# A change to a kernel

A Trainium2 kernel in Tile. Each change is traced through the code before it is run; then its result is given, and at the end why.

## The inputs

From the reference program:

~~~python
D_MODEL = 1024
BATCH = 1
SEQ = 2048
DEPTH = 1
DEC_BATCH = 8
DEC_SEQ = 8
PAST_LEN = 16384
PAGE_SIZE = 128
HEAD_DIM = 64
D_A = D_MODEL // 2
N_HEADS_A = D_A // HEAD_DIM
LORA_W = 64
LORA_A = 64
LORA_G = 128
D_SHIFT = 3 * D_A + LORA_W + LORA_A + LORA_G
D_POOL = D_MODEL - D_A
POOL_WINDOWS = (2, 4, 8, 16)
N_POOL_GROUPS = len(POOL_WINDOWS)
POOL_GD = D_POOL // N_POOL_GROUPS
POOL_BUF = max(POOL_WINDOWS) - 1
D_IN = D_SHIFT + D_POOL + 2 * D_MODEL
D_FF = 4 * D_MODEL
RMS_EPS = 1e-6
GN_EPS = HEAD_DIM * 1e-5
L2_EPS = 1e-12
kernel_name = 'rwkv7_multiscale_pool_gated_hybrid_step'
_drawn_inputs = setup_inputs
def setup_inputs(seed: int = 0) -> dict:
    key = jax.random.key(seed)
    ks = jax.random.split(key, 32)
    def nrm(k, shape, scale):
        return jax.random.normal(k, shape, jnp.float32) * scale
    L = DEPTH
    return {
        'x_prompt': nrm(ks[0], (BATCH, SEQ, D_MODEL), 1.0),
        'x_sample': nrm(ks[1], (DEC_BATCH, DEC_SEQ, D_MODEL), 1.0),
        'state_shift': nrm(ks[2], (L, DEC_BATCH, D_SHIFT), 1.0),
        'state_pool': nrm(ks[3], (L, DEC_BATCH, POOL_BUF, D_POOL), 1.0),
        'state_wkv': nrm(ks[4], (L, DEC_BATCH, N_HEADS_A, HEAD_DIM, HEAD_DIM), 0.3),
        'norm1_g': 1.0 + nrm(ks[5], (L, D_MODEL), 0.05),
        'w_in': nrm(ks[6], (L, D_MODEL, D_IN), D_MODEL ** -0.5),
        'mu_shift': jax.random.uniform(ks[7], (L, D_SHIFT), jnp.float32, 0.1, 0.9),
        'decay0': -1.0 + nrm(ks[8], (L, D_A), 0.5),
        'w_decay2': nrm(ks[9], (L, LORA_W, D_A), 0.1 * LORA_W ** -0.5),
        'a0': nrm(ks[10], (L, D_A), 0.1),
        'w_a2': nrm(ks[11], (L, LORA_A, D_A), 0.5 * LORA_A ** -0.5),
        'w_g2': nrm(ks[12], (L, LORA_G, D_A), LORA_G ** -0.5),
        'k_k': 0.85 + nrm(ks[13], (L, D_A), 0.05),
        'k_a': 1.0 + nrm(ks[14], (L, D_A), 0.05),
        'r_k': nrm(ks[15], (L, N_HEADS_A, HEAD_DIM), 0.1),
        'ln_x_g': 1.0 + nrm(ks[16], (L, D_A), 0.05),
        'ln_x_b': nrm(ks[17], (L, D_A), 0.02),
        'w_a_up': nrm(ks[18], (L, D_A, D_MODEL), D_A ** -0.5),
        'w_pool': nrm(ks[19], (L, N_POOL_GROUPS, POOL_GD, POOL_GD), POOL_GD ** -0.5),
        'pool_scale': 1.0 + nrm(ks[20], (L, D_POOL), 0.1),
        'w_b_up': nrm(ks[21], (L, D_POOL, D_MODEL), D_POOL ** -0.5),
        'w_o': nrm(ks[22], (L, D_MODEL, D_MODEL), D_MODEL ** -0.5),
        'norm2_g': 1.0 + nrm(ks[23], (L, D_MODEL), 0.05),
        'w_ff1': nrm(ks[24], (L, D_MODEL, D_FF), D_MODEL ** -0.5),
        'w_ff2': nrm(ks[25], (L, D_FF, D_MODEL), D_FF ** -0.5),
        'final_norm_g': 1.0 + nrm(ks[26], (D_MODEL,), 0.05),
    }
def setup_inputs(seed=0):
    import zlib
    import numpy as np
    out = dict(_drawn_inputs(seed))
    spreads = {}
    factors = {'w_decay2': 4.561, 'k_k': 3.491, 'ln_x_g': 4.096, 'ln_x_b': 8.0}
    for name, (base, spread) in spreads.items():
        noise = np.random.default_rng([zlib.crc32(name.encode()), seed]).standard_normal(out[name].shape)
        drawn = base * np.exp(spread * noise) if base else spread * noise
        out[name] = __import__('jax').numpy.asarray(drawn.astype(out[name].dtype))
    for name, factor in factors.items():
        out[name] = (out[name] * factor).astype(out[name].dtype)
    return out
~~~

## The kernel

This version passes the check below. Parts that the changes do not touch are left out, as marked.

~~~python
from contextlib import ExitStack
import numpy as np
import concourse.bacc as bacc
import concourse.bass as bass
import concourse.tile as tile
from concourse import mybir
from concourse._compat import with_exitstack
from concourse.bass_utils import run_bass_kernel_spmd
from concourse.masks import make_identity
F32 = mybir.dt.float32
F32R = mybir.dt.float32r
AF = mybir.ActivationFunctionType
ALU = mybir.AluOpType
AX = mybir.AxisListType
PSUM = bass.MemoryType.PSUM
DRAM = bass.MemoryType.DRAM
P = 128
PRIO = 300
BPRIO = 3000
NB = 448
STRETCH = 1.15
LAT = (48.0, 3.91, 4.6, 3.36, 1.7, 1.47, 2.01, 2.0, 5.75, 8.0, 2.02, 2.5)
ORDER = "A0 A1 A2 M0 A3 F0 M1 A4 F1 M2 F2 M3 F3 M4 F4"
HD = 64
NH = 8
NPAIR = 4
DA = 512
DM = 1024
DSH = 1792
DP = 512
C = 64
RMS_EPS = 1e-6
GN_EPS = HD * 1e-5
L2SQ = 1e-24
NEGE = -0.5 * float(np.exp(np.float64(-0.5)))
WINDOWS = (2, 4, 8, 16)
PB = 15
NAMES = ["x_prompt", "x_sample", "state_shift", "state_pool", "state_wkv", "norm1_g", "w_in", "mu_shift",
         "decay0", "w_decay2", "a0", "w_a2", "w_g2", "k_k", "k_a", "r_k", "ln_x_g", "ln_x_b", "w_a_up",
         "w_pool", "pool_scale", "w_b_up", "w_o", "norm2_g", "w_ff1", "w_ff2", "final_norm_g"]
def _blocks(tp, ts, cap, sample_at):
# ... lines 42 to 44 left out
    sizes[sb] -= ts
    spare, i = sum(sizes) - tp, 0
    while spare > 0:
        at = (0, nb - 1)[i % 2] if nb > 1 and i < 2 else i % nb
        sizes[at] -= C
        spare -= C
        i += 1
    blocks, o = [], 0
    for i, n in enumerate(sizes):
        blocks.append((o, n, ts if i == sb else 0))
        o += n
    return blocks
@with_exitstack
def hybrid_step(ctx: ExitStack, tc: tile.TileContext, a: dict, outs: list):
    nc = tc.nc
    TP = a["x_prompt"].shape[0]
    NS, LS = a["x_sample"].shape[0], a["x_sample"].shape[1]
    TS = NS * LS
    DFF = a["w_ff1"].shape[1]
    y_prompt, y_sample, o_pshift, o_ppool, o_pwkv, o_sshift, o_spool, o_swkv = outs
    xs_flat = a["x_sample"].rearrange("s t d -> (s t) d")
    ys_flat = y_sample.rearrange("s t d -> (s t) d")
    blocks = _blocks(TP, TS, NB, -2)
    SB = [i for i, x in enumerate(blocks) if x[2]][0]
    V, S, G, D = nc.vector, nc.scalar, nc.gpsimd, nc.sync
    cp = ctx.enter_context(tc.tile_pool(name="cp", bufs=1))
    dr = ctx.enter_context(tc.tile_pool(name="dr", bufs=1, space=DRAM))
    wp = ctx.enter_context(tc.tile_pool(name="wp", bufs=3))
    op_ = ctx.enter_context(tc.tile_pool(name="op", bufs=4))
    sp = ctx.enter_context(tc.tile_pool(name="sp", bufs=4))
    kp = ctx.enter_context(tc.tile_pool(name="kp", bufs=1))
    kw = ctx.enter_context(tc.tile_pool(name="kw", bufs=1))
    pp = ctx.enter_context(tc.tile_pool(name="pp", bufs=2, space=PSUM))
    def mm_ps(name):
        return pp.tile([P, 512], F32, tag="mm", name=name, bufs=4)
    def wk_ps(name):
        return pp.tile([P, 512], F32, tag="wk", name=name, bufs=3)
    ch_ps = wk_ps
    def st(nm):
        return sp.tile([P, 512], F32, tag="st", name=nm, bufs=5)
    def ft(nm):
        return sp.tile([P, NB], F32, tag="ft", name=nm, bufs=4)
    def pre_t(nm):
        return st(nm)
    def xrow(nm):
        return sp.tile([P, DM], F32, tag="xrow", name=nm, bufs=2)
    def pair_of(nm):
        out = []
        for h in "hl":
            t = [op_.tile([P, n, NB], F32R, tag=f"o{h}{n}", name=f"{nm}{h}{n}", bufs=2) for n in (4, 3, 1)]
            out.append(([x[:, i] for x in t for i in range(x.shape[1])], t[0]))
        return out
    ident = cp.tile([P, P], F32, name="ident")
    make_identity(nc, ident)
    mhalf = cp.tile([P, 1], F32, name="mhalf")
    G.memset(mhalf, -0.5)
    xinit = cp.tile([P, 16, 8], F32, name="xinit")
# ... lines 102 to 107 left out
    means = cp.tile([P, P], F32, name="means")
    G.memset(means, 1.0 / DM)
    class TensorOrder:
        def __init__(self):
            self.now, self.prev = 0.0, None
        def issue(self, ins, cost):
            if self.prev is not None:
                tc.add_manual_dep(ins.ins, self.prev.name,
                                  mybir.DependencyInfo(mybir.DependencyClass.NoSync, mybir.DependencyReason.DATA),
                                  reason="tensor engine order")
            self.prev = ins.ins
            self.now += cost
        def matmul(self, out, lhsT, rhs, start, stop):
            n = int(np.prod(rhs.shape[1:]))
            cost = max(4 * n / 2400.0, 0.03) if rhs.dtype == F32 else n / 2400.0 + 0.0135
            self.issue(nc.tensor.matmul(out, lhsT, rhs, start=start, stop=stop), cost)
        def transpose(self, out, in_, eye):
            self.issue(nc.tensor.transpose(out, in_, eye), 0.11)
    T = TensorOrder()
    split = {}
    def load_unit(parts, shape, name):
        key = name.split("_", 1)[1] + name[:2]
        hi = wp.tile([P, 1024], F32R, tag="whi", name=name + "h")
        lo = wp.tile([P, 1024], F32R, tag="wlo", name=name + "l")
        used = sum(src.shape[1] * src.shape[2] for src in parts)
        both = [(hi, "h"), (lo, "l")]
        if key in split:
            for (t, x), d in zip(both, split[key]):
                G.dma_start(out=t[:, :used], in_=d)
        else:
            raw, o = wp.tile([P, 1024], F32, tag="raw", name=name + "r", bufs=2), 0
            for src in parts:
                k, n = src.shape[1], src.shape[2]
                D.dma_start(out=raw[:, o:o + k * n].rearrange("p (k n) -> p k n", k=k), in_=src)
                o += k * n
            S.copy(hi[:, :used], raw[:, :used])
            V.tensor_tensor(lo[:, :used], raw[:, :used], hi[:, :used], op=ALU.subtract)
            split[key] = [dr.tile([P, used], F32, name=f"wd{name}{x}") for _, x in both]
            for (t, x), d in zip(both, split[key]):
                D.dma_start(out=d, in_=t[:, :used].bitcast(F32))
        r = lambda t: t[:, :used].rearrange("p (k n) -> p k n", n=shape[1])
        return r(hi), r(lo)
    def row_scale(xt, sz, name, rs=None):
        ss = kp.tile([P, 2], F32, tag="ss", name=name + "ss", bufs=4)
        junk = pre_t(name + "j")
        for h in range(2):
            S.activation(junk[:sz, :512], xt[:sz, h * 512:h * 512 + 512], AF.Square, accum_out=ss[:sz, h:h + 1])
        if rs is None:
            rs = kp.tile([P, 1], F32, tag="rs", name=name + "rs", bufs=4)
        V.tensor_tensor(rs[:sz], ss[:sz, 0:1], ss[:sz, 1:2], op=ALU.add)
        V.tensor_scalar(rs[:sz], rs[:sz], 1.0 / DM, RMS_EPS, op0=ALU.mult, op1=ALU.add)
        T.scaled = G.tensor_tensor(rs[:sz], rs[:sz], mhalf[:sz], op=ALU.pow)
        return rs
    def diagonals(col, tiles, name):
        dg = st(name).rearrange("p (j t) -> p j t", t=P)
        for j, (o, sz, kind, src) in enumerate(tiles):
            V.tensor_scalar(dg[:sz, j, :sz], ident[:sz, :sz], col[:sz, j:j + 1], float(DM), op0=ALU.mult, op1=ALU.mult)
        return dg
    def rows_of(dg, tiles, dst, name):
        ps = mm_ps(name)
        end = 0
        for j, (o, sz, kind, src) in enumerate(tiles):
            T.matmul(ps[:, o:o + sz], means[:sz], dg[:sz, j, :sz], start=True, stop=True)
            end = o + sz
        S.copy(dst[:, :end], ps[:, :end])
    def put_half(xt, o, sz, gc, hl, q, xd, name):
        pv = mm_ps(f"{name}tp{q}").rearrange("p (k t) -> p k t", k=4)[:, :, :sz]
# ... lines 175 to 181 left out
        for j in range(4):
            V.scalar_tensor_tensor(ll[j], pv[:, j], g[j], hh[j], op0=ALU.mult, op1=ALU.subtract)
        xc = st(f"{name}c{q}").rearrange("p (k t) -> p k t", k=4)[:, :, :sz]
        S.copy(xc, pv)
        D.dma_start(out=xd[q * 512:(q + 1) * 512, o:o + sz].rearrange("(k p) t -> p k t", p=P), in_=xc)
    zd, vd, gd, pd, yd, xd = [], [], [], [], [], []
    for b, (g0, n, s) in enumerate(blocks):
        zd.append(dr.tile([1280, n + s], F32, name=f"zd{b}"))
        vd.append(dr.tile([1 + n, DA], F32, name=f"vd{b}"))
        gd.append(dr.tile([2 * DM, n + s], F32, name=f"gd{b}"))
        pd.append(dr.tile([DP, n + s], F32, name=f"pd{b}"))
        yd.append(dr.tile([n + s, DA], F32, name=f"yd{b}"))
        xd.append(dr.tile([DM, n + s], F32, name=f"xd{b}"))
    vsd = dr.tile([NS, LS + 1, DA], F32, name="vsd")
    def segs(g, n):
        out = []
        for b, (g0, m, _) in enumerate(blocks):
            lo, hi = max(g, g0), min(g + n, g0 + m)
            if lo < hi:
                out.append((b, lo - g0, hi - lo, lo - g))
        return out
    def tok_tiles(b):
        g0, n, s = blocks[b]
        tl = [(o, min(P, n - o), "p", g0 + o) for o in range(0, n, P)]
        if s:
            tl.append((n, s, "s", 0))
        return tl
    def x_rows(xt, tile_):
        o, sz, kind, src = tile_
        D.dma_start(out=xt[:sz], in_=(a["x_prompt"][src:src + sz] if kind == "p" else xs_flat[src:src + sz]))
# ... lines 212 to 217 left out
    g1c = kp.tile([P, 8], F32, name="g1c")
    D.dma_start(out=g1c, in_=a["norm1_g"].rearrange("(k p) -> p k", p=P))
    hs_of, r1_of, rrow = {}, {}, {}
    def h_jobs(b):
        held = {}
        hs_of[b] = None
        def prep(j, t):
            if hs_of[b] is None:
                hs_of[b] = pair_of(f"h{b}")
                r1_of[b] = kp.tile([P, 5], F32, tag="r1", name=f"r1_{b}", bufs=2)
            if b:
                held[j] = xrow(f"x{b}_{t[0]}")
            else:
                if j == 0:
                    held["all"] = op_.tile([P, 8, NB], F32, tag="acc", name="xfirst", bufs=1).rearrange("p k t -> p (k t)")
                held[j] = held["all"][:, j * DM:(j + 1) * DM]
            x_rows(held[j], t)
        def scale(j, t):
            row_scale(held[j], t[1], f"n1_{b}_{t[0]}", r1_of[b][:, j:j + 1])
        def put(j, t, q):
            put_half(held[j], t[0], t[1], g1c, hs_of[b], q, xd[b], f"n1_{b}_{t[0]}")
            if q and b:
                scale(j, t)
        tiles = tok_tiles(b)
# ... lines 242 to 246 left out
    def h_rows(b, first_diagonals=None):
        rrow[b] = op_.tile([P, NB], F32, tag="rsx", name=f"rs1_{b}", bufs=2)
        rows_of(first_diagonals or diagonals(r1_of[b], tok_tiles(b), f"r1d{b}"), tok_tiles(b), rrow[b], f"r1r{b}")
    def staggered(tiles, prep, put):
        out = []
        for j, t in enumerate(tiles):
            out.append(lambda j=j, t=t: prep(j, t))
            if j:
                out += [lambda j=j - 1, t=tiles[j - 1], q=q: put(j, t, q) for q in range(2)]
        j = len(tiles) - 1
        return out + [lambda t=tiles[j], q=q: put(j, t, q) for q in range(2)]
# ... lines 258 to 263 left out
    carry = kp.tile([P, 10], F32, name="carry")
    G.memset(carry, 0.0)
    ucarry = kp.tile([P, 4, PB], F32, name="ucarry")
    G.memset(ucarry, 0.0)
    mu = kp.tile([P, 14], F32, name="mu")
    G.dma_start(out=mu, in_=a["mu_shift"].rearrange("(t p) -> p t", p=P))
    omu = kp.tile([P, 14], F32, name="omu")
    V.tensor_scalar(omu, mu, -1.0, 1.0, op0=ALU.mult, op1=ALU.add)
    muv = kp.tile([P, NPAIR, HD], F32, name="muv")
    lng = kp.tile([P, NPAIR, HD], F32, name="lng")
    lnb = kp.tile([P, NPAIR, HD], F32, name="lnb")
# ... lines 275 to 278 left out
    pscale = kp.tile([P, 4], F32, name="pscale")
    G.dma_start(out=pscale, in_=a["pool_scale"].rearrange("(t p) -> p t", p=P))
    nkk = kp.tile([P, 4], F32, name="nkk")
    G.dma_start(out=nkk, in_=a["k_k"].rearrange("(t p) -> p t", p=P))
    V.tensor_scalar(nkk, nkk, -1.0, None, op0=ALU.mult)
    hka = kp.tile([P, 4], F32, name="hka")
    G.dma_start(out=hka, in_=a["k_a"].rearrange("(t p) -> p t", p=P))
    V.tensor_scalar(hka, hka, 0.5, None, op0=ALU.mult)
    ohka = kp.tile([P, 4], F32, name="ohka")
    V.tensor_scalar(ohka, hka, -1.0, 1.0, op0=ALU.mult, op1=ALU.add)
    rkc = kp.tile([P, NPAIR], F32, name="rkc")
    for e in range(2):
        G.dma_start(out=rkc[e * 64:e * 64 + 64], in_=a["r_k"].rearrange("(q e) j -> e j q", e=2)[e])
    smask = kp.tile([P, P], F32, name="smask")
    G.memset(smask, 1.0)
    G.memset(smask.rearrange("p (c t) -> p c t", t=C)[:, :, 0:1], 0.0)
    smaskS = kp.tile([P, C], F32, name="smaskS")
    G.memset(smaskS, 1.0)
    G.memset(smaskS.rearrange("p (c t) -> p c t", t=LS)[:, :, 0:1], 0.0)
    maskA = kp.tile([P, 2, C], F32, name="maskA")
    maskS = kp.tile([P, 2, C], F32, name="maskS")
    for m in (maskA, maskS):
        G.memset(m[0:64], 1.0)
        G.affine_select(out=m[0:64, 0], in_=m[0:64, 0], compare_op=ALU.is_gt, fill=0.0, base=0,
                        pattern=[[1, C]], channel_multiplier=-1)
        G.affine_select(out=m[0:64, 1], in_=m[0:64, 1], compare_op=ALU.is_ge, fill=0.0, base=0,
                        pattern=[[1, C]], channel_multiplier=-1)
    for q in range(2):
        mv = maskS[0:64, q].rearrange("p (a b) -> p a b", b=LS)
        G.affine_select(out=mv, in_=mv, compare_op=ALU.is_ge, fill=0.0, base=0,
                        pattern=[[-LS, NS], [0, LS]], channel_multiplier=1)
        G.affine_select(out=mv, in_=mv, compare_op=ALU.is_ge, fill=0.0, base=LS - 1,
                        pattern=[[LS, NS], [0, LS]], channel_multiplier=-1)
    rowm = kp.tile([P, NS], F32, name="rowm")
    G.memset(rowm[0:64], 1.0)
    G.affine_select(out=rowm[0:64], in_=rowm[0:64], compare_op=ALU.is_ge, fill=0.0, base=0,
                    pattern=[[-LS, NS]], channel_multiplier=1)
    G.affine_select(out=rowm[0:64], in_=rowm[0:64], compare_op=ALU.is_ge, fill=0.0, base=LS - 1,
                    pattern=[[LS, NS]], channel_multiplier=-1)
    for m in (maskA, maskS, rowm):
        G.dma_start(out=m[64:128], in_=m[0:64])
    selw = kp.tile([P, 2, NPAIR, 16], F32, name="selw")
# ... lines 321 to 326 left out
    selr = kp.tile([16, 2, 2, NPAIR], F32, name="selr")
    G.memset(selr, 1.0)
    for lo in range(2):
        G.affine_select(out=selr, in_=selr, compare_op=ALU.is_ge, fill=0.0, base=0,
                        pattern=[[(1, -1)[lo], 2], [(8, -8)[lo], 2], [(2, -2)[lo], NPAIR]],
                        channel_multiplier=(-1, 1)[lo])
    icnt = kp.tile([P, NPAIR, 16], F32, name="icnt")
# ... lines 334 to 336 left out
    sst = kp.tile([P, 10, NS], F32, name="sst")
    shs = kp.tile([P, 10, NS], F32, name="shs")
    spt = kp.tile([P, 4, NS, PB], F32, name="spt")
    smap = {0: 0, 1: 1, 2: 2, 3: 3, 4: 4, 5: 5, 6: 6, 7: 7, 12: 8, 13: 9}
    for e in range(2):
        G.dma_start(out=vsd[:, 0, e * 256:(e + 1) * 256].rearrange("s (q i) -> s q i", i=HD),
                    in_=a["state_shift"][:, 2 * DA:3 * DA].rearrange("s (q e i) -> e s q i", e=2, i=HD)[e])
    G.dma_start(out=o_spool[:, 0:PB - LS, :], in_=a["state_pool"][:, LS:PB, :])
    zrow = st("zrow")
    G.memset(zrow[0:1, :DA], 0.0)
    G.dma_start(out=vd[0][0:1, :], in_=zrow[0:1, :DA])
    consts.close()
    g2c = kp.tile([P, 8], F32, name="g2c")
    G.dma_start(out=g2c, in_=a["norm2_g"].rearrange("(k p) -> p k", p=P))
# ... lines 351 to 353 left out
    def wkv_done(b):
        g0, n, s = blocks[b]
        return done["p"] * P >= g0 + n and (done["s"] or not s)
    jobs = []
    def tick(n=1):
        while n and jobs:
            cond, fn = jobs[0]
            if cond is not None and not cond():
                return
            jobs.pop(0)
            fn()
            n -= 1
    def flush():
        while jobs:
            cond, fn = jobs[0]
            while cond is not None and not cond():
                yield "blocked"
            jobs.pop(0)
            fn()
            yield
    def add_jobs(fns, cond=None):
        jobs.extend((cond, f) for f in fns)
    def gemm(ps, triples):
        for i, (w, x) in enumerate(triples):
            T.matmul(ps, w, x, start=(i == 0), stop=(i == len(triples) - 1))
            yield
    def products(wu, x, ks, n, o=0):
        wh, wl = wu
        hi, lo = x
        w = lambda t, k: t[:, k, :]
        col = lambda t, k: t[0][k][:, o:o + n]
        return [p for k in ks for p in ((w(wh, k), col(hi, k)), (w(wl, k), col(hi, k)), (w(wh, k), col(lo, k)))]
    def col_tile(b, hs, m, evac):
        g0, n, s = blocks[b]
        wu = (pre.pop(m, None) if b == 0 else None) or load_unit([w_in[:, :, m * P:(m + 1) * P]], (8, P), f"wi{b}_{m}")
        ps = mm_ps(f"pi{b}_{m}")
        yield from gemm(ps[:, :n + s], products(wu, hs, range(8), n + s))
        if b not in rrow:
            h_rows(b, None if b else dg0)
        evac(n + s, ps)
    def scaled_out(b, dst, ps):
        sz = dst.shape[1]
        with tc.high_priority(offset=PRIO):
            V.tensor_tensor(dst, ps[:, :sz], rrow[b][:, :sz], op=ALU.mult)
    def gate_tile(b, hs, m):
        g0, n, s = blocks[b]
        gt = st(f"gt{b}_{m}")
        yield from col_tile(b, hs, m, lambda sz, ps: scaled_out(b, gt[:, :sz], ps))
        S.activation(gt[:, :n + s], gt[:, :n + s], AF.Tanh, scale=0.5)
        D.dma_start(out=gd[b][(m - 18) * P:(m - 17) * P, :], in_=gt[:, :n + s])
    def lerp_tile(b, hs, m):
        g0, n, s = blocks[b]
        nt = n + s
        ci = smap[m]
        raw = st(f"zr{b}_{m}")
        zs = st(f"zs{b}_{m}")
        V.tensor_copy(raw[:, 0:1], carry[:, ci:ci + 1])
        def evac(sz, ps):
            scaled_out(b, raw[:, 1:1 + sz], ps)
            S.activation(zs[:, :sz], raw[:, 1:1 + sz], AF.Copy, scale=omu[:, m:m + 1])
# ... lines 414 to 416 left out
        if s:
            zp = sp.tile([P, NS, LS], F32, tag="zp", name=f"zp{b}_{m}", bufs=1)
# ... lines 419 to 424 left out
        D.dma_start(out=zd[b][ci * P:(ci + 1) * P, :], in_=zs[:, :nt])
    def values(b, hs):
        g0, n, s = blocks[b]
        tiles = tok_tiles(b)
# ... lines 429 to 441 left out
        for j, (o, sz, kind, src) in enumerate(tiles):
# ... lines 443 to 461 left out
    def pool_tile(b, hs, gi):
        g0, n, s = blocks[b]
        nt = n + s
        win = WINDOWS[gi]
        wpool = st(f"wpl{b}_{gi}")[:, :P]
        D.dma_start(out=wpool, in_=a["w_pool"][gi])
# ... lines 468 to 471 left out
        with tc.high_priority(offset=PRIO):
# ... lines 473 to 489 left out
            if s:
                E = LS + PB
# ... lines 492 to 507 left out
        return pt, us, wpool
    def pool_mix(b, gi, pt, us, wpool):
        g0, n, s = blocks[b]
        nt = n + s
# ... lines 512 to 521 left out
        D.dma_start(out=pd[b][gi * P:(gi + 1) * P, :], in_=p2[:, :nt])
# ... lines 523 to 543 left out
    def stage_A(b):
        hs = hs_of.pop(b)
        for i, m in enumerate((12, 13, 0, 1, 2, 3, 4, 5, 6, 7)):
            if i > 2:
# ... lines 548 to 551 left out
        for i, m in enumerate(range(18, 34)):
            tick()
            if i % 2 == 0 and i < 8:
                pt = yield from pool_tile(b, hs, i // 2)
                tick()
            yield from gate_tile(b, hs, m)
            if i % 2 and i < 8:
                pool_mix(b, i // 2, *pt)
        yield from flush()
    us_of = {}
    def u_jobs(b):
        held = {}
        def load(j, t):
            if j == 0:
                us_of[b] = pair_of(f"u{b}")
            o, sz, kind, src = t
            yt = pre_t(f"yin{b}_{o}")
            wg2 = st(f"wg{b}_{o}")
            D.dma_start(out=wg2, in_=a["w_g2"])
            lt = st(f"lin{b}_{o}")[:, :P]
            for e in range(2):
                D.dma_start(out=yt[:sz].rearrange("t (q e i) -> e t q i", e=2, i=HD)[e],
                            in_=yd[b][o:o + sz, e * 256:(e + 1) * 256].rearrange("t (q i) -> t q i", i=HD))
            D.dma_start(out=lt[:, :sz], in_=zd[b][1152:1280, o:o + sz])
            S.activation(lt[:, :sz], lt[:, :sz], AF.Tanh, scale=0.5)
            V.tensor_scalar(lt[:, :sz], lt[:, :sz], 0.5, 0.5, op0=ALU.mult, op1=ALU.add)
            held[j] = yt, lt, wg2
        def put(j, t):
            o, sz, kind, src = t
            yt, lt, wg2 = held.pop(j)
            k4 = lambda x: x[:, :512].rearrange("p (k t) -> p k t", k=4)[:, :, :sz]
            pg = k4(mm_ps(f"gT{b}_{o}"))
            for k in range(4):
                T.matmul(pg[:, k], wg2[:, k * P:(k + 1) * P], lt[:, :sz], start=True, stop=True)
            gs = k4(pre_t(f"gs{b}_{o}"))
            S.copy(gs, pg)
            ps = k4(mm_ps(f"yT{b}_{o}"))
            for k in range(4):
                T.transpose(ps[:, k], yt[:sz, k * P:(k + 1) * P], ident[:sz, :sz])
            V.tensor_tensor(gs, ps, gs, op=ALU.mult)
            uh, ul = us_of[b][0][1], us_of[b][1][1]
            S.copy(uh[:, :, o:o + sz], gs)
            V.tensor_tensor(ul[:, :, o:o + sz], gs, uh[:, :, o:o + sz], op=ALU.subtract)
        def pooled(k):
            g0, n, s = blocks[b]
            pt = ft(f"pin{b}_{k}")
            D.dma_start(out=pt[:, :n + s], in_=pd[b][k * P:(k + 1) * P, :])
            uh, ul = us_of[b][0][0][4 + k], us_of[b][1][0][4 + k]
            S.copy(uh[:, :n + s], pt[:, :n + s])
            V.tensor_tensor(ul[:, :n + s], pt[:, :n + s], uh[:, :n + s], op=ALU.subtract)
        out = []
        for j, t in enumerate(tok_tiles(b)):
            out += [lambda j=j, t=t: load(j, t), lambda k=j: pooled(k) if k < 4 else None, lambda j=j, t=t: put(j, t)]
        return out + [lambda k=k: pooled(k) for k in range(len(tok_tiles(b)), 4)]
    acc_of, ns_of, rs_of = {}, {}, {}
    def x_jobs(b):
        def load():
            nt = blocks[b][1] + blocks[b][2]
            acc_of[b] = op_.tile([P, 8, NB], F32, tag="acc", name=f"acc{b}", bufs=1)
            D.dma_start(out=acc_of[b][:, :, :nt], in_=xd[b].rearrange("(k p) t -> p k t", p=P))
        return [lambda: None, load]
    def norm_part(b, m):
        nt = blocks[b][1] + blocks[b][2]
        if m == 0:
            ns_of[b] = pair_of(f"n{b}")
            rs_of[b] = op_.tile([P, NB], F32, tag="rsx", name=f"rsc{b}", bufs=2)
        x, g, sums = acc_of[b][:, m, :nt], g2c[:, m:m + 1], rs_of[b][:, :nt]
        hh, ll = [ns_of[b][i][0][m][:, :nt] for i in range(2)]
        S.activation(hh, x, AF.Copy, scale=g)
        V.scalar_tensor_tensor(ll, x, g, hh, op0=ALU.mult, op1=ALU.subtract)
        if m == 0:
            S.activation(sums, x, AF.Square)
        else:
            sq = ft(f"sq{b}_{m}")[:, :nt]
            S.activation(sq, x, AF.Square)
            V.tensor_tensor(sums, sums, sq, op=ALU.add)
    rt_of = {}
    def norm_scale(b, part):
        tiles = tok_tiles(b)
        if part == 0:
            ps = mm_ps(f"ms{b}")
            for j, (o, sz, kind, src) in enumerate(tiles):
                T.matmul(ps[:sz, j:j + 1], rs_of[b][:, o:o + sz], means[:, 0:1], start=True, stop=True)
            rt = rt_of[b] = kp.tile([P, 5], F32, tag="r1", name=f"rt{b}", bufs=2)
            for j, (o, sz, kind, src) in enumerate(tiles):
                V.tensor_scalar(rt[:sz, j:j + 1], ps[:sz, j:j + 1], RMS_EPS, None, op0=ALU.add)
                G.tensor_tensor(rt[:sz, j:j + 1], rt[:sz, j:j + 1], mhalf[:sz], op=ALU.pow)
        else:
            rows_of(diagonals(rt_of.pop(b), tiles, f"md{b}"), tiles, rs_of[b], f"mr{b}")
    def stage_M(b, after, direct):
        g0, n, s = blocks[b]
        nt = n + s
        us = us_of.pop(b)
# ... lines 645 to 676 left out
    def back_jobs(b):
        return [lambda m=m: norm_part(b, m) for m in range(8)] + [lambda: norm_scale(b, 0)] + 6 * [lambda: None] + [lambda: norm_scale(b, 1)]
    def stage_F(b, u_next, direct):
        g0, n, s = blocks[b]
        nt = n + s
# ... lines 682 to 684 left out
        for g in range(DFF // 512):
            gh, gl, late = [], [], []
            def square(f, ps):
                rl = ft(f"rl{b}_{g}_{f}")
                V.scalar_tensor_tensor(rl[:, :nt], ps[:, :nt], 0.0, rs, op0=ALU.max, op1=ALU.mult)
                S.activation(rl[:, :nt], rl[:, :nt], AF.Square)
                gh.append(op_.tile([P, NB], F32R, tag="gh", name=f"gh{b}_{g}_{f}", bufs=4))
                gl.append(op_.tile([P, NB], F32R, tag="gl", name=f"gl{b}_{g}_{f}", bufs=4))
                S.copy(gh[f][:, :nt], rl[:, :nt])
                V.tensor_tensor(gl[f][:, :nt], rl[:, :nt], gh[f][:, :nt], op=ALU.subtract)
# ... lines 695 to 735 left out
    def out_jobs(b):
        def turn(t, held):
            o, sz, kind, src = t
            held.append(xrow(f"xo{b}_{o}"))
            for h in range(2):
                held.append(st(f"gf{b}_{o}_{h}"))
                D.dma_start(out=held[-1], in_=a["final_norm_g"][h * 512:(h + 1) * 512].unsqueeze(0).to_broadcast([P, 512]))
            acc = acc_of[b]
            for h in range(2):
                ps = mm_ps(f"xo{b}_{o}r{h}")
                for j in range(4):
                    T.transpose(ps[:sz, j * P:(j + 1) * P], acc[:, 4 * h + j, o:o + sz], ident)
                S.copy(held[0][:sz, h * 512:(h + 1) * 512], ps[:sz])
        def put(t, held):
            o, sz, kind, src = t
            xt = held[0]
            rs = row_scale(xt, sz, f"nf{b}_{o}")
            for h in range(2):
                c = slice(h * 512, (h + 1) * 512)
                V.scalar_tensor_tensor(xt[:sz, c], xt[:sz, c], rs[:sz, 0:1], held[1 + h][:sz], op0=ALU.mult, op1=ALU.mult)
            D.dma_start(out=y_prompt[src:src + sz] if kind == "p" else ys_flat[src:src + sz], in_=xt[:sz])
# ... lines 757 to 790 left out
    def t5(nm):
        return kw.tile([P, NPAIR, P], F32, tag="t5", name=nm, bufs=8)
    xt_fix = kw.tile([P, 2, NPAIR, C], F32, name="xtf")
    G.memset(xt_fix, 0.0)
    b0_fix = kw.tile([P, 2, NPAIR, 32], F32, name="b0f")
    G.memset(b0_fix, 0.0)
    dx_fix = []
    for i in range(2):
        t = dr.tile([32, 32, 32], F32, name=f"dxf{i}")
        G.dma_start(out=t.rearrange("s (a x) t -> (s a) (x t)", a=4), in_=b0_fix.rearrange("p c q t -> p (c q t)"))
        dx_fix.append(t)
    sstate = {"S": kw.tile([P, NPAIR, HD], F32, tag="spk", name="spk_init", bufs=2)}
    G.memset(sstate["S"], 0.0)
    def wkv_sub(t0, nch, idx, sample):
        TT = nch * C
        nm = f"k{idx}"
        L = LS if sample else C
        ns = TT // L
        def t5v(n2):
            t = t5(nm + n2)
            return t[:, :, :TT]
        zr = t5v("zr")
        zk = t5v("zk")
        lwa = kw.tile([65, 2, P], F32, tag="lw", name=nm + "lw")[:, :, :TT]
        lw, la = lwa[:, 0], lwa[:, 1]
        pieces = [(SB, blocks[SB][1], TT, 0)] if sample else segs(t0, TT)
        for ib, lo, ln, off in pieces:
# ... lines 818 to 832 left out
        S.activation(td, psd, AF.Tanh, scale=0.5)
# ... lines 834 to 837 left out
        S.activation(ta, psa, AF.Tanh, scale=0.5)
        yield 2.0
        V.tensor_scalar(td, td, 1.0, None, op0=ALU.add)
# ... lines 841 to 843 left out
        Pt = kw.tile([P, NPAIR, 2 * (C + 8)], F32, tag="Pt", name=nm + "Pt")
        Pt = Pt[:, :, :ns * (L + 1)].rearrange("p q (c t) -> p q c t", t=L + 1)
# ... lines 846 to 849 left out
        pc = kw.tile([P, NPAIR, NS], F32, tag="pc", name=nm + "pc", bufs=3)[:, :, :ns].unsqueeze(3)
        G.tensor_copy(pc, Pt[:, :, :, L:L + 1])
        Pi = t5v("Pi")
        S.activation(Pi, cs, AF.Exp, scale=-NEGE)
# ... lines 854 to 856 left out
        V.tensor_tensor(kkn, zk, nkk.unsqueeze(2).to_broadcast([P, NPAIR, TT]), op=ALU.mult)
# ... lines 858 to 860 left out
        V.tensor_tensor(k2, k2, zk, op=ALU.mult)
        V.scalar_tensor_tensor(ta, ta, 1.0, kkn, op0=ALU.add, op1=ALU.mult)
# ... lines 863 to 866 left out
        V.tensor_tensor(rk, zr, k2, op=ALU.mult)
        yield 4.0
        pnb = wk_ps(nm + "pnb")
        for i, src in enumerate((sq, rk)):
            for q in range(4):
                T.matmul(pnb[0:16, :TT], selw[:, i, q], src[:, q], start=(i == 0 and q == 0), stop=(i == 1 and q == 3))
        nbs = kw.tile([16, P], F32, tag="nbs", name=nm + "nbs")[:, :TT]
# ... lines 874 to 879 left out
        dv = kw.tile([P, 2, NPAIR], F32, tag="dv", name=nm + "dv", bufs=3)[:, :nch]
        V.tensor_scalar(dv, pnt[:, :, 0], L2SQ, -2.0, op0=ALU.max, op1=ALU.mult)
        V.reciprocal(dv, dv)
        bon = kw.tile([P, NH], F32, tag="bon", name=nm + "bon", bufs=3)[:, :4 * nch]
        V.tensor_copy(bon.rearrange("p (c q) -> p c q", q=4), pnt[:, :, 1])
        yield "next"
        WE = kw.tile([P, 2, NPAIR, P], F32, tag="WE", name=nm + "WE")
        WO = kw.tile([P, 2, NPAIR, P], F32, tag="WO", name=nm + "WO")
        BK = kw.tile([P, 2, NPAIR, P], F32, tag="BK", name=nm + "BK")
        LM = kw.tile([P, 2, NPAIR, P], F32, tag="LM", name=nm + "LM")
        E, O = slice(0, 64), slice(64, 128)
# ... lines 891 to 908 left out
        vt = kw.tile([P, 2, NPAIR, HD], F32, tag="vt", name=nm + "vt")[:, :nch]
# ... lines 910 to 922 left out
        V.tensor_tensor(qi(vq), qi(vq), qi(vt), op=ALU.subtract)
        V.tensor_tensor(qi(vq), qi(vq), cb(muv), op=ALU.mult)
        yield 2.0
        V.tensor_tensor(qi(vt), qi(vt), qi(vq), op=ALU.add)
        pair = [kw.tile([P, 2, NPAIR, HD], F32, tag=tag, name=nm + tag) for tag in ("sve", "svo")]
        svs = [[t[:, c] for t in pair] for c in range(nch)]
        D.dma_start(out=pair[0][64:128, :nch], in_=vt[0:64])
        D.dma_start(out=pair[1][0:64, :nch], in_=vt[64:128])
        bkT = []
        for c in range(nch):
            mask = (maskS if sample else maskA).rearrange("p a b -> p (a b)")
            yield LAT[11]
            bkT.append(t5(f"{nm}bkT{c}"))
            halves = ((E, O, WE), (O, E, WO))
            pgs = [wk_ps(f"{nm}pg{c}{e}").rearrange("p (q t) -> p q t", q=4) for e in range(2)]
            for q in range(4):
                for pg, (rs, ro, W) in zip(pgs, halves):
                    T.matmul(pg[:, q], BK[rs, c, q], W[rs, c, q], start=True, stop=True)
            pt = ch_ps(f"{nm}pt{c}").rearrange("p (q t) -> p q t", q=4)
            for q in range(4):
                T.transpose(pt[:, q], BK[:, c, q], ident)
            S.copy(bkT[c], pt)
            mb = mask.unsqueeze(1).to_broadcast([P, 4, P])
            for pg, (rs, ro, W) in zip(pgs, halves):
                V.tensor_tensor(LM[rs, c], pg[rs], mb[rs], op=ALU.mult)
                V.tensor_tensor(W[ro, c], pg[ro], mb[ro], op=ALU.mult)
            V.tensor_tensor(LM[:, c, :, 0:C], LM[:, c, :, 0:C], dv[:, c].unsqueeze(2).to_broadcast([P, NPAIR, C]),
                            op=ALU.mult)
        Np = kw.tile([P, 16, 16], F32, tag="Np", name=nm + "Np")
        npb = 16 * nch
        dn = dr.tile([32, 32, 32], F32, tag="dn", name=nm + "dn", bufs=2)
# ... lines 954 to 959 left out
            D.dma_start(out=dn[x * 4 * nch:(x + 1) * 4 * nch].rearrange("x s t -> s x t"),
                        in_=LM[r0:r0 + 32, :nch, :, k * 32:k * 32 + 32].rearrange("s c q t -> s (c q) t"))
        half = [(h, g, slice(h * 16, h * 16 + 16), (g * 2 + h) * 32) for g in range(2) for h in range(2)]
        for h, g, hs, r0 in half:
            D.dma_start(out=Np[r0:r0 + npb], in_=dn[:npb, hs, hs])
        yield "next"
        Xp = kw.tile([P, 16, 8], F32, tag="Xp", name=nm + "Xp")
        tm = kw.tile([P, 16, 8], F32, tag="tm", name=nm + "tm")
        with tc.high_priority(offset=BPRIO):
            V.memset(Np.rearrange("p s t -> p (s t)")[:, 0:256:17], 1.0)
            V.tensor_copy(Xp, xinit)
            for i in range(14, -1, -1):
                V.tensor_tensor(tm[:, i:, :], Xp[:, i:, :], Np[:, i, i:].unsqueeze(2).to_broadcast([P, 16 - i, 8]),
# ... lines 973 to 977 left out
        X2 = kw.tile([P, 2, NPAIR, 32], F32, tag="X2", name=nm + "X2")
        XB = kw.tile([P, 2, NPAIR, 32], F32, tag="XB", name=nm + "XB")
        B1 = XB
        B0 = b0_fix
        XT = xt_fix
        D.dma_start(out=X2[:, :nch].rearrange("p c q t -> p (c q t)"),
                    in_=dx[:, :npb].rearrange("s (x y) t -> x s (y t)", x=4))
        xf = lambda t: t[:, :nch].rearrange("p c q t -> p (c q t)")
        V.transpose(xf(XB), xf(X2))
        yield "solved"
        blk = lambda t: t[:, :256].rearrange("p (c q t) -> p c q t", c=2, q=4)
        p3 = blk(ch_ps(nm + "p3"))
        probs = [(c, q, x * 32, (x % 2) * 32) for c in range(nch) for q in range(4) for x in range(4)]
        for c, q, r0, k0 in probs:
            r = slice(r0, r0 + 32)
            T.matmul(p3[r, c, q, 0:16], LM[r, c, q, k0:k0 + 32], XB[r, c, q, 0:16], start=True, stop=True)
        S.copy(B0[:, :nch, :, 0:16], p3[:, :nch, :, 0:16])
        yield LAT[1]
        p4 = blk(ch_ps(nm + "p4"))
        for c, q, r0, k0 in probs:
# ... lines 998 to 1001 left out
        for x in range(4):
            S.copy(XT[x * 32:x * 32 + 32, :nch, :, (x % 2) * 32:(x % 2) * 32 + 32], X2[x * 32:x * 32 + 32, :nch])
        yield LAT[2]
        p1 = blk(ch_ps(nm + "p1"))
        quads = [(c, q, slice(e * 64, e * 64 + 32), slice(e * 64 + 32, e * 64 + 64))
# ... lines 1007 to 1009 left out
        for e in range(2):
            y = slice(e * 64 + 32, e * 64 + 64)
            S.copy(B1[y, :nch], p1[y, :nch])
        yield LAT[3]
        p2 = blk(ch_ps(nm + "p2"))
        for c, q, x, y in quads:
            T.matmul(p2[x, c, q], B1[y, c, q], X2[y, c, q], start=True, stop=True)
        for e in range(2):
            x = slice(e * 64, e * 64 + 32)
            S.copy(XT[x, :nch, :, 32:64], p2[x, :nch])
        yield "next"
        py = pp.tile([P, 2, NPAIR, HD], F32, tag="py", name=nm + "py", bufs=1)[:, :nch]
        def heads_of(c):
            SE, SO = svs[c]
            return ((0, slice(0, 64), slice(64, 128), WE, SE), (1, slice(64, 128), slice(0, 64), WO, SO))
        def chain_in(c):
            heads = heads_of(c)
            pr = ch_ps(f"{nm}pr{c}")[:, :256].rearrange("p (q i) -> p q i", q=4)
            for q in range(4):
                for e, rs, ro, W, sx in heads:
                    T.matmul(pr[rs, q], W[:, c, q, 0:C], sx[:, q], start=True, stop=True)
            for q in range(4):
                for e, rs, ro, W, sx in heads:
                    T.matmul(py[rs, c, q], W[:, c, q, C:P], sx[:, q], start=(c == 0 and q == 0), stop=False)
            rsb = kw.tile([P, NPAIR, HD], F32, tag="rsb", name=f"{nm}rsb{c}")
            S.copy(rsb, pr)
            return rsb
# ... lines 1037 to 1043 left out
        for c in (() if sample else range(nch)):
# ... lines 1045 to 1063 left out
            PC = pc[:, :, c].to_broadcast([P, NPAIR, HD])
            spk = kw.tile([P, NPAIR, HD], F32, tag="spk", name=f"{nm}spk{c}", bufs=2)
            V.tensor_tensor(spk, pe, sstate["S"], op=ALU.add)
# ... lines 1067 to 1074 left out
        W = ng * HD
        sm = kw.tile([P, NH], F32, tag="sm", name=nm + "sm", bufs=2)[:, :ng]
# ... lines 1077 to 1081 left out
        V.tensor_reduce(sm, pyh, axis=AX.X, op=ALU.add)
        G.tensor_scalar(sm, sm, -1.0 / HD, None, op0=ALU.mult)
        yc = f8("yc", t5)
        V.tensor_tensor(h8(yc), pyh, bc(sm), op=ALU.add)
# ... lines 1086 to 1088 left out
        V.tensor_reduce(sm, h8(yq), axis=AX.X, op=ALU.add)
        G.tensor_scalar(sm, sm, 1.0 / HD, GN_EPS, op0=ALU.mult, op1=ALU.add)
        G.tensor_tensor(sm, sm, mhalf.to_broadcast([P, ng]), op=ALU.pow)
        yield 4.0
        V.tensor_tensor(h8(yc), h8(yc), bc(sm), op=ALU.mult)
        V.tensor_tensor(c2(yc), c2(yc), cb(lng), op=ALU.mult)
        yield 2.0
        vf = vt.rearrange("p c q i -> p (c q) i")
        V.tensor_tensor(vf, vf, bc(bon), op=ALU.mult)
        V.tensor_tensor(c2(yc), c2(yc), cb(lnb), op=ALU.add)
        yield 2.0
        V.tensor_tensor(c2(yc), c2(yc), qi(vt), op=ALU.add)
# ... lines 1101 to 1109 left out
    def s5(nm):
        return t5(nm).rearrange("p q t -> p (q t)").rearrange("p (s i) -> p s i", s=NS)
    def sample_chain(nm, WE, WO, LM, bkT, XT, dv, pc, svx, py):
        raws = []
        def load(q):
            raws.append(s5(f"{nm}si{q}"))
            D.dma_start(out=raws[q], in_=swkv_in[q])
        load(0)
        yield 4.0
        for q in range(4):
# ... lines 1120 to 1130 left out
            M = [s5(f"{nm}am{q}"), s5(f"{nm}rm{q}")]
# ... lines 1132 to 1148 left out
            rsb = kw.tile([P, NPAIR, HD], F32, tag="rsb", name=f"{nm}rsb{q}")
# ... lines 1150 to 1178 left out
    def wkv_stream():
        t0, sample = 0, False
        while t0 < TP or not sample:
            if not sample and SB in ready and (t0 >= blocks[SB][0] + blocks[SB][1] or t0 >= TP):
                yield wkv_sub(None, 1, TP // P, True)
                sample = True
            elif t0 < TP and all(x[0] in ready for x in segs(t0, P)):
                yield wkv_sub(t0, 2, t0 // P, False)
                t0 += P
            else:
                yield None
    def final_states():
        with tc.high_priority(offset=PRIO):
# ... lines 1192 to 1210 left out
            for h in range(3):
                k = (4, 4, 2)[h]
                pt = mm_ps(f"sshT{h}")
                for i in range(k):
                    T.transpose(pt[0:NS, i * P:(i + 1) * P], shs[:, 4 * h + i], ident)
                oq = t5(f"oq{h}").rearrange("p q t -> p (q t)")[:NS]
                S.copy(oq[:, :k * P], pt[0:NS, :k * P])
                c0 = (0, 512, 1536)[h]
                D.dma_start(out=o_sshift[:, c0:c0 + k * P], in_=oq[:, :k * P])
    def run_streams():
        main, subs = main_stream(), wkv_stream()
        main_on = more = True
        live, mark = [], 0.0
        stepping = lambda: live and live[-1][2]
        while main_on or more or live:
            if more and not stepping():
                cur = next(subs, "end")
                if cur == "end":
# ... lines 1229 to 1232 left out
                    else:
                        final_states()
                elif cur is not None:
                    live.append([cur, T.now, True])
                    mark = T.now
            due = [x for x in live if x[1] <= T.now]
            if due:
                x = due[0]
                lat = next(x[0], "end")
                if lat == "end":
                    live.remove(x)
                elif lat == "tail":
                    x[2] = False
                elif lat == "next":
                    mark = x[1] = T.now
                elif isinstance(lat, str):
                    x[1] = max(T.now, mark + LAT[0])
                else:
                    x[1] = T.now + STRETCH * lat
            elif main_on:
                v = next(main, "end")
                if v == "end":
                    main_on = False
                elif v == "blocked":
                    assert live
                    T.now = max(T.now, min(x[1] for x in live))
            elif live:
                T.now = max(T.now, min(x[1] for x in live))
    run_streams()
def kernel(**inputs):
    arr = {k: np.ascontiguousarray(np.asarray(inputs[k])) for k in NAMES}
    tp = arr["x_prompt"].shape[1]
    ns, ls = arr["x_sample"].shape[:2]
    for k in NAMES:
        if k not in ("x_sample", "final_norm_g"):
            arr[k] = arr[k].reshape(arr[k].shape[1:])
    oshapes = [(tp, DM), (ns, ls, DM), (DSH,), (PB, DP), (NH, HD, HD), (ns, DSH), (ns, PB, DP), (ns, NH, HD, HD)]
    nc = bacc.Bacc("TRN2", target_bir_lowering=False, num_devices=1)
    aps = {k: nc.dram_tensor(f"in_{k}", arr[k].shape, mybir.dt.from_np(arr[k].dtype), kind="ExternalInput").ap()
           for k in NAMES}
    outs = [nc.dram_tensor(f"out_{i}", s, F32, kind="ExternalOutput").ap() for i, s in enumerate(oshapes)]
    with tile.TileContext(nc, schedule_with_timeline_sim=True) as tc:
        hybrid_step(tc, aps, outs)
    r = run_bass_kernel_spmd(nc, [{f"in_{k}": arr[k] for k in NAMES}], core_ids=[0])
    o = [np.asarray(r.results[0][f"out_{i}"]) for i in range(len(oshapes))]
    return (o[0][None], o[1], o[2][None, None], o[3][None, None], o[4][None, None], o[5][None], o[6][None], o[7][None])
~~~

## The check

Each version is built for the chip and then run in the instruction-level simulator with its race detector on. The run must end, and the outputs must be finite and agree with the reference within bounds. A version can fail by a data race, a semaphore race, a deadlock, NaN or inf, wrong values, a read of memory that it has not written, or a refusal by the build. The simulator fills memory that was never written with NaN and refuses most reads of bytes that still belong to an earlier tile. Tile gives a tile its slot at its first write; tiles of one tag take their slots in the order in which the code first writes them, while other ready work may be reordered; a deadlock over slots is found when the kernel is built. The race detector takes semaphore waits and drains, with what follows from them, as order. Queue order serves between TensorE's matmuls and transposes, except in the row-tile case below; on another engine it does not order a compute instruction's write after an earlier compute instruction's read, whatever the distance. It also counts as data races, when nothing orders them, two engines on one PSUM bank and 32-partition quadrant, reads included; two matmuls from different row tiles of one tiling mode into one bank and quadrant; and two Pool instructions in which different Q7 cores both read or both write the same 16 partitions, the cores being counted from each operand's start partition. A wait on an engine's compute instruction covers its earlier compute instructions. Most reads of SBUF or PSUM bytes last written under another tensor's name are refused, padding included.

## Change 1, to the kernel above

~~~diff
--- before.py
+++ after.py
@@ -69,7 +69,7 @@
     V, S, G, D = nc.vector, nc.scalar, nc.gpsimd, nc.sync
     cp = ctx.enter_context(tc.tile_pool(name="cp", bufs=1))
     dr = ctx.enter_context(tc.tile_pool(name="dr", bufs=1, space=DRAM))
-    wp = ctx.enter_context(tc.tile_pool(name="wp", bufs=3))
+    wp = ctx.enter_context(tc.tile_pool(name="wp", bufs=4))
     op_ = ctx.enter_context(tc.tile_pool(name="op", bufs=4))
     sp = ctx.enter_context(tc.tile_pool(name="sp", bufs=4))
     kp = ctx.enter_context(tc.tile_pool(name="kp", bufs=1))
@@ -135,7 +135,7 @@
             for (t, x), d in zip(both, split[key]):
                 G.dma_start(out=t[:, :used], in_=d)
         else:
-            raw, o = wp.tile([P, 1024], F32, tag="raw", name=name + "r", bufs=2), 0
+            raw, o = xrow(name + "r"), 0
             for src in parts:
                 k, n = src.shape[1], src.shape[2]
                 D.dma_start(out=raw[:, o:o + k * n].rearrange("p (k n) -> p k n", k=k), in_=src)
~~~

### Trace

1. Hunks.
 - Hunk 1: `wp` goes from `bufs=3` to `bufs=4`. It touches tags `whi` and `wlo`, `[P, 1024]` F32R, 4096 bytes per partition each.
 - Hunk 2: the staging tile `raw` in `load_unit` leaves `wp` tag `raw` (two slots) and becomes `xrow(name + "r")`: pool `sp`, tag `xrow`, `[P, DM]` F32, `bufs=2`.

2. Space. The extra slots of `whi` and `wlo` cost 2 × 4096 = 8192 bytes per partition. The vanished tag `raw` returns 2 × 4096 = 8192. The printed tags balance to zero, and `xrow` keeps its size because DM = 1024. No growth closes this.

3. Shape and writers. Is every byte of the new `raw` written before its read? `D.dma_start(out=raw[:, o:o + k * n]...)` covers `:used`, and `S.copy(hi[:, :used], raw[:, :used])` and the subtract read only `:used`. For `wi0_m`, used = 8 × 128 = 1024, the whole tile. `raw` is SBUF F32 as before. ScalarE, VectorE and a DMA may all access SBUF, so they are legal.

4. Four slots of `whi`/`wlo` only lengthen prefetch. Their readers are the matmuls of `gemm`, in code order on TensorE, so a fifth unit waits on a unit already issued. No cycle comes from hunk 1.

5. Who else holds `xrow`? In `h_jobs`, `if b: held[j] = xrow(...)` is filled at once by `x_rows(held[j], t)`. Block 0 uses `xfirst` under tag `acc`, so it takes none. In `out_jobs`, `turn` takes one and `put` finishes it. The new third user is `load_unit` whenever `key in split` is false.

6. When is that branch taken? Key for `wi0_18` is `"18" + "wi"`, the same as for `wi1_18`. All of stage A0's column tiles are therefore first loads and take the raw path, except those found in `pre`, whose filling is in lines left out. Later blocks read back from `split`.

7. Blocks. With TP = 2048, TS = 64 and five blocks of 448, the sum less 64 is 2176. The spare 128 comes off the first and last, giving 384, 448, 448, 384 (+64), 384. Block 1 has tiles of 128, 128, 128 and 64.

8. Job order for block 1, from `staggered`: prep 0, prep 1, put 0 q0, put 0 q1, prep 2, put 1 q0, put 1 q1, prep 3, and so on. Old trip: prep 0 in slot 0, prep 1 in slot 1; put 0 reads x0 and `if q and b: scale(j, t)` ends its use; prep 2 then takes slot 0. Two slots were exactly enough, with both occupied between prep 1 and put 0 q1.

9. Do raw loads fall into that window? ORDER begins `A0 A1`, and `stage_A(1)` starts with `hs_of.pop(1)`, so block 1's preps and puts must be issued before that, beside A0. `stage_A` calls `tick()` (one job) before each of 16 gate tiles, and once more after each pool tile; each gate tile calls `load_unit`. Where the jobs are added is in `main_stream`, left out; the tick structure is what would serve them.

10. By hand: one tick issues prep 0 (x0, slot 0). A gate tile's raw takes slot 1, and is freed by its own copy and subtract. The next tick issues prep 1 (x1), which takes the slot that frees first, legally slot 1. The next gate tile, say m, then asks for `raw`. Both slots hold x0 and x1. x0 is freed only after put 0 q0, put 0 q1 and `scale`, all later in the code.

11. Could those puts run ahead of the blocked load? Slots of one tag go out in the order of first writes, but reads may be reordered. put 0 works through `put_half`, whose `mm_ps(...tp{q})` tile is transposed from `xt`; the transposing lines are left out, but PSUM `pv` can only be filled by TensorE from `xt`. Through `T.issue`, each TensorE instruction gets `tc.add_manual_dep` on its predecessor. The transposes of put 0 thus follow tile m's matmuls.

12. Tile m's matmuls need `hi` and `lo`, which need `raw`, which needs x0's slot, which needs put 0's transposes, which follow tile m's matmuls. The loop closes. The old tag `raw` had private slots whose readers were only the copy and subtract, so this edge did not exist.

13. Does the cycle depend on timing? No: the code fixes first-write order and TensorE order. Extra `whi` slots do not help, since `raw` itself cannot be placed. `out_jobs` holds one `xrow` across ticks, a lesser risk, not needed here.

14. Forecast: shapes, space and written bytes hold. The fault met first should be a slot cycle over `xrow` during A0, found while the kernel is built. The remaining doubt is the unseen queueing of block 1's jobs; if all ran in `flush()`, no load would fall between them.

Verdict before the run: it deadlocks (chance of passing: 8 in 100).

### Result

The version deadlocked.

~~~text
DeadlockException: Deadlock detected!
Tile k1Xp_3238 (needed by I-3241, InstTensorCopy from kernel.py::970) is waiting for a slot of tag 'Xp' of pool 'kw' (bufs=1); all of that tag's slots are held by k0Xp_1755.
Tile k1Pt_2843 (needed by I-2844, InstMemset from kernel.py::846) is waiting for a slot of tag 'Pt' of pool 'kw' (bufs=1); all of that tag's slots are held by k0Pt_1261.
Tile wi0_2r_627 (needed by I-628, InstDMACopy from kernel.py::141) is waiting for a slot of tag 'xrow' of pool 'sp' (bufs=2); all of that tag's slots are held by x1_0_575, x1_128_620.
Tile k1lw_2708 (needed by I-2805, InstMemset from kernel.py::827) is waiting for a slot of tag 'lw' of pool 'kw' (bufs=1); all of that tag's slots are held by k0lw_1108.
If the tiles on a line above must be live at the same time, raise bufs= for their tag or give some of them another tag.
  line 1274, in kernel: with tile.TileContext(nc, schedule_with_timeline_sim=True) as tc:
~~~

## Trying a fix

Steps 10 to 12 found it: `wi0_2r_627` is the blocked `raw`, its `xrow` slots are held by `x1_0_575` and `x1_128_620`, though at a lerp tile. Staging needs slots that no later transpose frees; a `wlo` slot fits without growth.

~~~diff
--- before.py
+++ after.py
@@ -136,5 +136,5 @@
                 G.dma_start(out=t[:, :used], in_=d)
         else:
-            raw, o = xrow(name + "r"), 0
+            raw, o = wp.tile([P, 1024], F32, tag="wlo", name=name + "r"), 0
             for src in parts:
                 k, n = src.shape[1], src.shape[2]
~~~

`xrow` returns to its former holders. Each `raw` is first written before its own `lo` and freed by the copy and subtract. Where three `wlo` slots sufficed before, at most two older `lo` tiles remain stuck, so two plus `raw` plus `lo` fits four. Space equals the first version: eight slots of 4096 bytes. The remaining risk is F32 and F32R sharing a tag, and unseen loads; both look small. Chance of passing: 88 in 100.

The patched version passed the check.

The pass confirms that staging in a `wlo` slot breaks the cycle and fits the build; the patched version was not run on a chip. The patch cures the fault for the check and keeps four slots each of `whi` and `wlo`. It gives up one `wlo` slot to `raw` during a first load. "at most two older `lo` tiles remain stuck" is counted partly over left-out lines; the `bufs=4` hunk was not tested alone.

## Why change 1 failed

The deciding rule is the check's: tiles of one tag get slots in the order of first write. Other ready work may overtake a blocked first write, but the puts that would free its slot come behind matmuls that need it. TensorE order, set by `tc.add_manual_dep` in `T.issue`, makes that wait circular. Before the change the `raw` tag had two slots of its own, freed by the copy and subtract of earlier weights.

On a chip. The build stops while the instructions are being ordered, so no program exists and nothing reaches a chip.

The trace in hindsight. Steps 8 and 12 decided it, with the TensorE order of step 11.

Step 4 is false in "Their readers are the matmuls of `gemm`": on a first load `hi` is also read by the subtract, and both tiles by the DMAs into `split[key]`. No cycle follows from that.

Step 10 placed the block at a gate tile ("The next gate tile, say m, then asks for `raw`"). The message names a load of m = 2, a lerp tile in the first loop of `stage_A`. Steps 9 and 10 guessed which ticks serve block 1's preps. Step 11 inferred the transposes from left-out lines, and its "can only be filled by TensorE" is too strong, since VectorE and ScalarE can write PSUM too.

The result settles step 14's doubt about `flush()`: both preps came before that load. Step 13's lesser risk in `out_jobs` did not show; in the patched version weights no longer share `xrow`.

To carry over. When a temporary moves into a tag that other tiles share, count that tag's live tiles at each new first write, and check whether their release needs an instruction that is ordered behind the temporary's consumers, here by TensorE order.
